# A change to a kernel

A Trainium2 kernel in Tile. Each change is traced through the code before it is run; then its result is given, and at the end why.

## The inputs

From the reference program:

~~~python
D_MODEL = 1024
BATCH = 1
SEQ = 1024
DEPTH = 2
GRID_W = 64
CTX_LEN = 256
EPS = 1e-6
N_BRANCH = 4
BRANCH_W = D_MODEL // 4
MLA_HEADS = 4
MLA_NOPE = 64
MLA_ROPE = 32
MLA_V = 64
MLA_QK = MLA_NOPE + MLA_ROPE
Q_LORA = 256
KV_LORA = 128
ROPE_THETA = 10000.0
Q_BLOCK = 128
S5_GROUP = 16
S5_GROUPS = BRANCH_W // S5_GROUP
S5_STATE = 64
LRU_BLOCKS = 4
LRU_BLOCK_W = BRANCH_W // LRU_BLOCKS
LRU_CONV = 4
LRU_C = 8.0
POOL_WINDOWS = (2, 4, 8, 16)
POOL_GROUP_W = BRANCH_W // len(POOL_WINDOWS)
OFF_KROPE = KV_LORA
OFF_S5 = OFF_KROPE + MLA_ROPE
OFF_LRU = OFF_S5 + BRANCH_W
OFF_CQ = OFF_LRU + BRANCH_W
OFF_POOL = OFF_CQ + Q_LORA
OFF_GATE = OFF_POOL + BRANCH_W
OFF_MERGE = OFF_GATE + N_BRANCH * BRANCH_W
IN_W = OFF_MERGE + N_BRANCH * D_MODEL
IN_SPLITS = (OFF_KROPE, OFF_S5, OFF_LRU, OFF_CQ, OFF_POOL, OFF_GATE, OFF_MERGE)
MEM_W = OFF_CQ
MEM_SPLITS = (OFF_KROPE, OFF_S5, OFF_LRU)
kernel_name = 'hybrid_mla_s5_rglru_pool_diffusion_block'
~~~

The reference program's inputs, by name, type and shape:

~~~text
x: float32 [1, 1024, 1024]
c: float32 [1, 1024]
ctx: float32 [1, 256, 1024]
c_ctx: float32 [1024]
w_ada: float32 [2, 1024, 3072]
b_ada: float32 [2, 3072]
norm_g: float32 [2, 1024]
w_in: float32 [2, 1024, 6304]
mla_q_norm: float32 [2, 256]
mla_kv_norm: float32 [2, 128]
mla_w_uq: float32 [2, 256, 384]
mla_w_ukv: float32 [2, 128, 512]
mla_q_gain: float32 [2, 96]
mla_k_gain: float32 [2, 96]
s5_a_re: float32 [2, 2, 16, 64]
s5_a_im: float32 [2, 2, 16, 64]
s5_log_dt: float32 [2, 2, 16]
s5_b_re: float32 [2, 2, 16, 64, 16]
s5_b_im: float32 [2, 2, 16, 64, 16]
s5_c_re: float32 [2, 2, 16, 16, 64]
s5_c_im: float32 [2, 2, 16, 16, 64]
s5_d: float32 [2, 256]
s5_w_glu: float32 [2, 256, 256]
lru_conv_w: float32 [2, 4, 256]
lru_conv_b: float32 [2, 256]
lru_lambda: float32 [2, 2, 256]
lru_w_a: float32 [2, 2, 4, 64, 64]
lru_b_a: float32 [2, 2, 256]
lru_w_x: float32 [2, 2, 4, 64, 64]
lru_b_x: float32 [2, 2, 256]
pool_w: float32 [2, 4, 64, 64]
pool_b: float32 [2, 256]
pool_scale: float32 [2, 256]
w_branch: float32 [2, 4, 256, 1024]
w_out: float32 [2, 1024, 1024]
~~~

## The kernel

This version passes the check below. Parts that the changes do not touch are left out, as marked.

~~~python
import math
from contextlib import ExitStack
from itertools import chain
import numpy as np
import concourse.bass as bass
import concourse.tile as tile
from concourse import mybir
F32 = mybir.dt.float32
F32R = mybir.dt.float32r
I32 = mybir.dt.int32
AF = mybir.ActivationFunctionType
ALU = mybir.AluOpType
AX = mybir.AxisListType
PSUM = bass.MemoryType.PSUM
DRAM = bass.MemoryType.DRAM
D = 1024
NK = 8
NCTX = 256
NLAT = 1024
NT = NCTX + NLAT
DEPTH = 2
EPS = 1e-6
HEADS = 4
QSCALE = 96.0 ** -0.5
CH = [(0, 256), (256, 512), (768, 512)]
SC = 192
MLA, S5B, LRUB, POOLB = 0, 1, 2, 3
ORDER = [POOLB, LRUB, MLA, S5B]
BSCALE = {MLA: 0.25, S5B: 0.0625, LRUB: 0.25, POOLB: 0.25}
V_BADA, V_G, V_QN, V_KVN, V_QG, V_KG, V_KRG = 0, 24, 32, 34, 35, 37, 38
V_D, V_CW, V_CB, V_LAM, V_BA, V_BX, V_PB, V_PS = 39, 41, 49, 51, 55, 59, 63, 65
NV = 67
def view(ap, *dims):
    total = int(np.prod(dims))
    ap = ap[:, 0:total]
    if len(dims) == 1:
        return ap
    names = "abcd"[:len(dims)]
    return ap.rearrange(f"p ({' '.join(names)}) -> p {' '.join(names)}", **dict(zip(names, dims)))
def bc(ap, shape):
    return ap.to_broadcast(shape)
def col3(ap):
    return ap.rearrange("p (a b) -> p a b", b=1)
class Net:
    def __init__(self, nc, tc, I, out, ctx):
        self.nc, self.tc, self.I, self.out = nc, tc, I, out
        self.uid = 0
        pool = lambda name, bufs, **kw: ctx.enter_context(tc.tile_pool(name=name, bufs=bufs, **kw))
        self.pk = pool("keep", 1)
        self.wraw, self.whl = pool("wraw", 2), pool("whl", 4)
        self.stream, self.chain = pool("stream", 3), pool("chain", 2)
        self.psg, self.pss, self.psm, self.psp = (
            pool(n, b, space=PSUM) for n, b in (("psg", 2), ("pss", 3), ("psm", 2), ("psp", 1)))
        self.dp = pool("dram", 1, space=DRAM)
    def name(self, s):
        self.uid += 1
        return f"{s}{self.uid}"
    def phase(self, name):
        return self.tc.tile_pool(name=self.name(name), bufs=1, reuse_waits="tile")
    def t(self, pool, tag, n, bufs=None, dt=F32):
        kw = {} if bufs is None else {"bufs": bufs}
        return pool.tile([128, n], dt, tag=tag, name=self.name(tag), **kw)
    def st(self, n=512):
        return self.stream.tile([128, 512], F32, tag="st", name=self.name("st"))[:, 0:n]
    def sc(self, n=512):
        return self.chain.tile([128, 512], F32, tag="sc", name=self.name("sc"))[:, 0:n]
    def ps(self):
        return self.psm.tile([128, 512], F32, tag="m", name=self.name("pm"))
    def pg(self):
        return self.psg.tile([128, 512], F32, tag="g", name=self.name("pg"))
    def pS(self):
        return self.pss.tile([128, 512], F32, tag="s", name=self.name("pS"))
    def pP(self):
        return self.psp.tile([128, 512], F32, tag="p", name=self.name("pP"))
    def dram(self, shape, nm):
        return self.dp.tile(list(shape), F32, name=self.name(nm))
    def dma(self, out, in_):
        self.nc.sync.dma_start(out=out, in_=in_)
    def hp(self, off=6000):
        return self.tc.high_priority(offset=off)
    def tt(self, out, a, b, op, eng=None):
        (eng or self.nc.vector).tensor_tensor(out=out, in0=a, in1=b, op=op)
    def stt(self, out, a, s, b, op0, op1):
        self.nc.vector.scalar_tensor_tensor(out=out, in0=a, scalar=s, in1=b, op0=op0, op1=op1)
    def ts(self, out, a, s1, s2, op0, op1, eng=None):
        kw = {} if op1 is None else {"op1": op1}
        (eng or self.nc.vector).tensor_scalar(out=out, in0=a, scalar1=s1, scalar2=s2, op0=op0, **kw)
    def act(self, out, a, func, bias=None, scale=1.0, accum=None):
        kw = {}
        if bias is not None:
            kw["bias"] = bias
        if accum is not None:
            kw["accum_out"] = accum
        self.nc.scalar.activation(out=out, in_=a, func=func, scale=scale, **kw)
    def mm(self, out, lhsT, rhs, start=True, stop=True):
        self.nc.tensor.matmul(out=out, lhsT=lhsT, rhs=rhs, start=start, stop=stop)
    def tr(self, out, in_, ident):
        self.nc.tensor.transpose(out=out, in_=in_, identity=ident)
    def rsqrt(self, y, v, t):
        self.ts(y.bitcast(I32), v.bitcast(I32), -0.5, 1597463007.0, ALU.mult, ALU.add)
        for _ in range(3):
            self.tt(t, y, y, ALU.mult)
            self.stt(t, t, -0.5, v, ALU.mult, ALU.mult)
            self.stt(y, t, 1.5, y, ALU.add, ALU.mult)
    def split(self, hi, lo, src, eng=None):
        self.act(hi, src, AF.Copy)
        self.tt(lo, src, hi.bitcast(F32), ALU.subtract, eng)
    def gain_split(self, hi, lo, src, gain):
        self.act(hi, src, AF.Identity, scale=gain)
        self.stt(lo, src, gain, hi.bitcast(F32), ALU.mult, ALU.subtract)
    def load_w(self, src, nk, small=False):
        m = src.shape[1] // nk
        out = []
        with self.hp():
            for i in range(0, nk * m, 512):
                n = min(512, nk * m - i)
                raw = self.wraw.tile([128, 512], F32, tag="wr", name=self.name("wr"))
                th, tl, w, kw = ("wph", "wpl", 256, {"bufs": 2}) if small else ("wh", "wl", 512, {})
                hi = self.whl.tile([128, w], F32R, tag=th, name=self.name(th), **kw)
                lo = self.whl.tile([128, w], F32R, tag=tl, name=self.name(tl), **kw)
                self.dma(raw[:, 0:n], src[:, i:i + n])
                self.split(hi[:, 0:n], lo[:, 0:n], raw[:, 0:n])
                out += [(hi[:, c:c + m], lo[:, c:c + m]) for c in range(0, n, m)]
        return out
    def gemm(self, ps, w, xh, xl):
        n, last = 0, len(w) * 3 - 1
        for k, (hi, lo) in enumerate(w):
            for a, b in ((lo, xh), (hi, xl), (hi, xh)):
                self.mm(ps, a, b(k), n == 0, n == last)
                n += 1
    def hgemm(self, w, ci, m=128, ps=None):
        s0, n = CH[ci]
        ps = self.pg() if ps is None else ps
        self.gemm(ps[0:m, 0:n], w, lambda k: self.Hh[:, k, s0:s0 + n], lambda k: self.Hl[:, k, s0:s0 + n])
        return ps[0:m, 0:n]
    def prologue(self):
        nc, I = self.nc, self.I
# ... lines 138 to 153 left out
        ms(k[32:64, 6:7], 0.0)
        self.ones, self.halfpi, self.halves, self.sgn = k[:, 0:1], k[:, 1:2], k[:, 2:4], k[:, 4:5]
        self.qmask = [k[:, 5:6], k[:, 6:7]]
        self.vec = []
        for l in range(DEPTH):
            a = self.t(pk, f"vec{l}", NV)
            self.dma(a, I["vec"][l])
            self.vec.append(a)
        self.mod = [view(self.t(pk, f"mod{l}", 48), 24, 2) for l in range(DEPTH)]
        cv, t = self.t(pk, "cv", 16), self.sc(16)
        self.dma(cv, I["cvec"])
        self.act(t, cv, AF.Tanh, scale=0.5)
        self.stt(cv, t, 1.0, cv, ALU.add, ALU.mult)
        ch = view(self.t(pk, "chl", 32, dt=F32R), 8, 4)
        self.split(ch[:, :, 0:2], ch[:, :, 2:4], view(cv, 8, 2))
        self.cact = ch
    def ada(self, l, c, bank):
        pt = bank()
        for k in range(NK):
            with self.hp():
                raw = self.wraw.tile([128, 512], F32, tag="wr", name=self.name("wa"))
                hi = self.whl.tile([128, 512], F32R, tag="wh", name=self.name("wah"))
                lo = self.whl.tile([128, 512], F32R, tag="wl", name=self.name("wal"))
                self.dma(raw, self.I["w_ada"][l, c, k])
                self.split(hi, lo, raw)
            for i, w in enumerate((lo, hi)):
                self.mm(pt[0:4], self.cact[:, k], w, k == 0 and i == 0, k == NK - 1 and i == 1)
            yield
        row = self.st()
        self.act(row[0:4], pt[0:4], AF.Copy)
        yield
        pq = bank()
        for i in range(4):
            self.tr(pq[:, 4 * i:4 * i + 4], row[0:4, 128 * i:128 * i + 128], self.ident[0:4, 0:4])
        self.ada_end(l, 4 * c, 4, pq)
        yield
    def ada_first(self, i, pool):
        for c in (i // 2, 2 + i // 2):
            cols = slice(256 * (i % 2), 256 * (i % 2) + 256)
            bank = self.pP()
            pt, pq = bank[0:4, 0:256], bank[:, 256:264]
            for k in range(0, NK, 2):
                raw, hi, lo = self.t(pool, "wa", 512, 8), self.t(pool, "wah", 512, 4, F32R), self.t(pool, "wal", 512, 4, F32R)
                self.dma(view(raw, 2, 256), self.I["w_ada"][0, c, k:k + 2].rearrange("k p n -> p k n")[:, :, cols])
                self.split(hi, lo, raw, self.nc.gpsimd if i > 0 and k < 4 else None)
                for d in range(2):
                    for w in (lo, hi):
                        self.mm(pt, self.cact[:, k + d], w[:, 256 * d:256 * d + 256], k + d == 0 and w is lo, k + d == NK - 1 and w is hi)
            row = self.st()
            self.act(row[0:4, 0:256], pt, AF.Copy)
            for t in range(2):
                self.tr(pq[:, 4 * t:4 * t + 4], row[0:4, 128 * t:128 * t + 128], self.ident[0:4, 0:4])
            self.ada_end(0, 4 * c + 2 * (i % 2), 2, pq)
    def ada_end(self, l, f, n, pq):
        col = lambda v: bc(col3(self.vec[l][:, v:v + n]), [128, n, 2])
        mo = self.mod[l][:, f:f + n]
        pq = view(pq, n, 4)
        self.stt(mo, pq[:, :, 0:2], 0.5, col(V_BADA + f), ALU.mult, ALU.add)
        self.stt(mo, pq[:, :, 2:4], 0.5, mo, ALU.mult, ALU.add)
        if 8 <= f < 16:
            self.stt(mo, mo, 1.0, col(V_G + f - 8), ALU.add, ALU.mult)
    def stats(self, ci, parts, pool, R):
        s0, n = CH[ci]
        nt = n // 128
        pt = self.ps()
        for t in range(nt):
            for i, p in enumerate(parts):
                self.mm(pt[:, t:t + 1], p[:, t * 128:(t + 1) * 128], self.ones, i == 0, i == len(parts) - 1)
        sm = self.t(pool, "nsm", 12, 3)
        v, y, w = sm[:, 0:nt], sm[:, 4:4 + nt], sm[:, 8:8 + nt]
        self.ts(v, pt[:, 0:nt], 1.0 / D, EPS, ALU.mult, ALU.add)
        self.rsqrt(y, v, w)
        yield
        rv = view(self.t(pool, "rv", 512), nt, 128)
        self.nc.vector.tensor_copy(out=rv, in_=bc(col3(y), [128, nt, 128]))
        pr = self.ps()
        for t in range(nt):
            self.tr(pr[:, t * 128:(t + 1) * 128], rv[:, t], self.ident)
        self.act(R[:, s0:s0 + n], pr[:, 0:n], AF.Copy)
        yield
    def build_h(self, l, ci, x, R, ks):
        s0, n = CH[ci]
        who = 1 if ci == 0 else 0
        for k in ks:
            tmp = self.st(n)
            A = self.mod[l][:, 8 + k, who:who + 1]
            B = self.mod[l][:, k, who:who + 1]
            hi = self.Hh[:, k, s0:s0 + n]
            self.stt(tmp, x[:, k], A, R[:, s0:s0 + n], ALU.mult, ALU.mult)
            self.act(hi, tmp, AF.Identity, bias=B)
            self.stt(self.Hl[:, k, s0:s0 + n], tmp, B, hi.bitcast(F32), ALU.add, ALU.subtract)
    def tok_sums(self, out, parts, ones):
        pt = self.pP()
        nt = parts[0].shape[1] // 128
        c = ones.shape[1]
        for t in range(nt):
            for i, p in enumerate(parts):
                self.mm(pt[:, t * c:(t + 1) * c], p[:, t * 128:(t + 1) * 128], ones, i == 0, i == len(parts) - 1)
        src = pt[:, 0:nt * c]
        if c > 1:
            src = src.rearrange("p (a b) -> p a b", b=c)
        self.nc.vector.tensor_copy(out=out, in_=src)
    def mla_in(self, l, pa):
        I, vec = self.I, self.vec[l]
        ckv = view(self.t(pa, "lat", 2 * NT, dt=F32R), 2, NT)
        kz = view(self.t(pa, "lat2", 2 * NT), 2, NT)
        m = {"sums": view(self.t(pa, "sums", 30), 3, 10), "ckv": ckv, "krT": kz[:, 0], "zg": kz[:, 1], "rope": self.t(pa, "rope", NT)}
        self.dma(m["rope"], I["rope"])
        sv = m["sums"]
        bank = iter([self.pg, self.pg, self.pS, self.pS, self.pS, self.ps])
        ws = [self.load_w(w, NK) for w in (I["w_in"][l, 0], I["w_kr"][l])]
        for part, ci in [(0, 1), (1, 1), (0, 0), (1, 0), (0, 2), (1, 2)] if l > 0 else [(p, ci) for p in range(2) for ci in (1, 2, 0)]:
            s0, n = CH[ci]
            cols = slice(s0, s0 + n)
            ps = self.hgemm(ws[part], ci, 64 if part else 128, next(bank)())
            sq = self.sc(n)
            with self.hp():
                if part == 0:
                    self.gain_split(ckv[:, 0, cols], ckv[:, 1, cols], ps, vec[:, V_KVN:V_KVN + 1])
                    self.act(sq, ps, AF.Square)
                else:
                    self.stt(m["krT"][0:64, cols], ps, vec[0:64, V_KRG:V_KRG + 1], m["rope"][0:64, cols], ALU.mult, ALU.mult)
                    self.act(sq[0:32], ps[0:32], AF.Square)
            rows = 32 if part else 128
            self.tok_sums(sv[:, part, s0 // 128:(s0 + n) // 128], [sq[0:rows]], self.ones[0:rows])
        return m
    def mla_kv(self, l, m, pa):
        nc, I, vec = self.nc, self.I, self.vec[l]
        sv, ckv, krT, zg = m["sums"], m["ckv"], m["krT"], m["zg"]
        sel = self.t(pa, "sel", 128)
        (knh, knl), (wvh, wvl) = self.load_w(I["w_ukv"][l], 2)
        self.dma(sel[0:64], I["sel"])
        st = self.t(pa, "mst", 192)
        rkv, r2, tmp = st[:, 0:10], st[:, 10:20], st[:, 20:30]
        zk, rkh = (st[:, a:a + 40].rearrange("p (t h) -> p t h", h=4) for a in (32, 72))
        z2r = st[:, 112:192].rearrange("p (t h r) -> p t h r", h=4, r=2)
# ... lines 290 to 294 left out
        for s0, n in CH:
            ps = self.pS()[:, 0:n]
            self.mm(ps, sel[0:64], krT[0:64, s0:s0 + n])
            self.act(rb[:, s0:s0 + n], ps, AF.Copy)
        for pr in range(2):
            for s0, n in CH:
                ps = self.pS()[:, 0:n]
                wp = slice(pr * 128, pr * 128 + 128)
                self.gemm(ps, [(knh[:, wp], knl[:, wp])], lambda k: ckv[:, 0, s0:s0 + n], lambda k: ckv[:, 1, s0:s0 + n])
                sq = self.sc(n)
                self.act(sq, ps, AF.Square)
                self.act(zg[:, s0:s0 + n], ps, AF.Identity, scale=vec[:, V_KG:V_KG + 1])
                self.tok_sums(zk[:, s0 // 128:(s0 + n) // 128, 2 * pr:2 * pr + 2], [sq], self.halves)
            z2, rk2 = (a[:, :, 2 * pr:2 * pr + 2] for a in (zk, rkh))
            sn2 = z2r[:, :, 2 * pr, :]
# ... lines 310 to 317 left out
            for a in range(2):
                h = 2 * pr + a
                no, ro = (slice(0, 64), slice(64, 128)) if a == 0 else (slice(64, 128), slice(0, 64))
                for s0, n in CH:
                    nt, t0 = n // 128, s0 // 128
                    kb = view(self.t(pa, "kb", 512, 2), nt, 2, 64)
                    src = z2r[:, t0:t0 + nt, h].rearrange("p t (r c) -> p t r c", c=1)
                    self.act(kb, bc(src, [128, nt, 2, 64]), AF.Copy)
                    ps = self.pS()
                    for t in range(nt):
                        self.tr(ps[:, t * 128:(t + 1) * 128], kb[:, t].rearrange("p a b -> p (a b)"), self.ident)
                    o = self.sc(n)
# ... lines 330 to 341 left out
    def cq_in(self, l, m, lat, pa):
# ... lines 343 to 345 left out
        for f in range(2):
            w = self.load_w(self.I["w_in"][l, 1 + f], NK)
            for ci in lat:
                s0, n = CH[ci]
                ps = self.hgemm(w, ci)
                sq = self.sc(n)
                with self.hp():
                    self.gain_split(m["cq"][0][:, f, s0:s0 + n], m["cq"][1][:, f, s0:s0 + n], ps, vec[:, V_QN + f:V_QN + f + 1])
                    self.act(sq, ps, AF.Square)
                self.tok_sums(cqs[:, f, s0 // 128:(s0 + n) // 128], [sq], self.ones)
        t0 = CH[lat[0]][0] // 128
        self.tt(sv[:, 2, t0:], cqs[:, 0, t0:], cqs[:, 1, t0:], ALU.add)
    def mla_q(self, l, m, lat, pa):
        I, vec, sv, (cqh, cql), rope = self.I, self.vec[l], m["sums"], m["cq"], m["rope"]
# ... lines 360 to 363 left out
        for h in range(HEADS):
# ... lines 365 to 369 left out
            for ci in lat:
                s0, n = CH[ci]
                ps = self.pS()[:, 0:n]
                self.gemm(ps, w[a::2], lambda f: cqh[:, f, s0:s0 + n], lambda f: cql[:, f, s0:s0 + n])
                sq, q = self.sc(n), self.sc(n)
                self.act(sq, ps, AF.Square)
                self.act(q[no], ps[no], AF.Identity, scale=qg[no])
                self.stt(q[ro], ps[ro], qg[ro], rope[ro, s0:s0 + n], ALU.mult, ALU.mult)
                self.tok_sums(qv[:, 0, s0 // 128:(s0 + n) // 128, h:h + 1].rearrange("p a b -> p (a b)"), [sq], self.qmask[a])
                self.dma(m["qD"][h][:, s0:s0 + n], q)
        z, y, w = qv[:, 0, t0:], qv[:, 1, t0:], qv[:, 2, t0:]
        nt = 10 - t0
        self.ts(tmp[:, t0:], sv[:, 2, t0:], EPS / 256, EPS * EPS, ALU.mult, ALU.add)
        self.ts(z, z, 1.0 / 96, None, ALU.mult, None)
        self.tt(z, z, bc(col3(tmp[:, t0:]), [128, nt, 4]), ALU.add)
        self.rsqrt(y, z, w)
        self.ts(z, y, QSCALE, None, ALU.mult, None)
        m["scale"] = qv[:, 0]
    def attention(self, m, lat, oD, pt_):
        nc = self.nc
        scale = m["scale"]
        for h in range(HEADS):
# ... lines 392 to 400 left out
            for q0 in starts:
# ... lines 402 to 407 left out
                for b in range(2):
                    P, sm = self.t(pt_, "P", NT, 4), self.t(pt_, "sm", 12, 4)
                    Ps.append(P)
                    cs = list(range(0, nk, 512))
                    mx3, su3 = sm[:, 0:len(cs)], sm[:, 4:4 + len(cs)]
                    mx, nb, su, rs = sm[:, 3:4], sm[:, 8:9], sm[:, 9:10], sm[:, 10:11]
                    Ss = []
                    for i, c0 in enumerate(cs):
                        n = min(512, nk - c0)
                        S = self.pS()[:, 0:n]
                        Ss.append(S)
                        for j, (a, k) in enumerate(((1, 0), (0, 1), (0, 0))):
                            self.mm(S, qt[:, a, b * 128:(b + 1) * 128], kt[:, k, c0:c0 + n], j == 0, j == 2)
                        nc.vector.tensor_reduce(out=mx3[:, i:i + 1], in_=S, axis=AX.X, op=ALU.max)
                    nc.vector.tensor_reduce(out=mx, in_=mx3, axis=AX.X, op=ALU.max)
                    sc = scale[:, q0 // 128 + b, h:h + 1]
                    self.ts(nb, mx, sc, -1.0, ALU.mult, ALU.mult)
                    for i, c0 in enumerate(cs):
                        n = min(512, nk - c0)
                        self.act(P[:, c0:c0 + n], Ss[i], AF.Exp, bias=nb, scale=sc, accum=su3[:, i:i + 1])
# ... lines 428 to 432 left out
                for kp in range(npair):
                    T = self.ps()
                    for i in range(2):
                        for b in range(2):
                            c = (2 * kp + i) * 128
                            self.tr(T[:, (2 * i + b) * 128:(2 * i + b + 1) * 128], Ps[b][:, c:c + 128], self.ident)
                    pt = view(self.t(pt_, "pt", 1024, 3, F32R), 2, 512)
                    self.split(pt[:, 0], pt[:, 1], T)
                    for i in range(2):
                        k = 2 * kp + i
                        for j in range(2):
                            self.mm(po[:, 0:256], vt[:, k], pt[:, j, i * 256:(i + 1) * 256], k == 0 and j == 0, k == 2 * npair - 1 and j == 1)
                for b in range(2):
                    self.tr(po[0:64, 256 + 128 * b:384 + 128 * b], rn[:, b], self.ident)
# ... lines 447 to 451 left out
    def lru_in(self, l, pa):
        vec, out = self.vec[l], []
        segs = [(0, 256, 0), (256, 1024, 259)]
        for f in range(2):
            w = self.load_w(self.I["w_in"][l, 3 + f], NK)
            xp = self.t(pa, "xp", 1312, 2)
            for c in (0, 258, 259, 1285):
# ... lines 459 to 466 left out
            for s0, n, p0 in segs:
# ... lines 468 to 470 left out
                for k in range(1, 4):
                    self.stt(o, xp[:, p0 + k:p0 + k + n], cw(k), o, ALU.mult, ALU.add)
            out.append(xl)
        return out
    def lru(self, l, xls, oD, outs, pa, pr):
        nc, I, vec = self.nc, self.I, self.vec[l]
        sp = self.t(pa, "lsp", 36)
        lam = vec[:, V_LAM:V_LAM + 4]
        e, z, z2, acc, p4, m4 = (sp[:, 4 * i:4 * i + 4] for i in range(6))
        hba = sp[:, 24:32]
        self.stt(e, lam, -1.0, lam, ALU.mult, ALU.max)
# ... lines 482 to 485 left out
        self.tt(z2, z, z, ALU.mult)
        nc.vector.memset(acc, 1.0 / 17)
        for d in (15, 13, 11, 9, 7, 5, 3, 1):
            self.tt(acc, acc, z2, ALU.mult)
            self.ts(acc, acc, 1.0 / d, None, ALU.add, None)
        self.tt(acc, acc, z, ALU.mult)
        self.ts(z2, lam, -1.0, 0.0, ALU.mult, ALU.max)
        self.stt(acc, acc, 2.0, z2, ALU.mult, ALU.add)
        self.ts(p4, acc, 4.0, None, ALU.mult, None)
        self.ts(m4, acc, -4.0, None, ALU.mult, None)
        self.ts(hba, vec[:, V_BA:V_BA + 8], 0.5, None, ALU.mult, None)
        wg = self.t(pa, "wg", 1024)
        self.dma(wg, I["w_lru"][l])
        wgv = view(wg, 2, 2, 2, 128)
        for f in range(2):
            xl = xls[f]
            y = self.t(pr, "ly", NT)
            for d in range(2):
# ... lines 504 to 506 left out
                for s0, n in CH:
                    for g, dst in ((0, tr), (1, ti)):
                        ps = self.ps()[:, 0:n]
                        self.mm(ps, wgv[:, d, g, f], xl[:, s0:s0 + n])
                        self.act(dst[:, s0:s0 + n], ps, AF.Tanh, bias=hba[:, 4 * g + c:4 * g + c + 1], scale=0.5)
                self.act(a, tr, AF.Exp, bias=col(m4), scale=col(m4))
                self.act(th, tr, AF.Tanh, bias=col(p4), scale=col(p4))
                self.act(tr, a, AF.Square)
                self.stt(th, tr, 1.0, th, ALU.add, ALU.mult)
                self.act(th, th, AF.Sqrt, scale=0.25)
# ... lines 517 to 529 left out
    def pool_in(self, l, lat, pa):
        out = []
        for f in range(2):
            w = self.load_w(self.I["w_in"][l, 5 + f], NK)
            xp = self.t(pa, "xp", 1312, 2)
            for c, n in ((0, 8), (264, 16), (1304, 8)):
                self.nc.gpsimd.memset(xp[:, c:c + n], 0.0)
            for ci in lat:
# ... lines 538 to 540 left out
                with self.hp():
                    self.act(xp[:, off:off + n], ps, AF.Copy)
            out.append(xp)
        return out
    def pool(self, l, xps, oD, lat, pa, pr):
        nc, I, vec = self.nc, self.I, self.vec[l]
# ... lines 547 to 551 left out
        segs = [(0, 256, 8)] if 0 in lat else []
        segs.append((256, 1024, 280))
        W = 1312
        b = 0 if 0 in lat else 272
        g = nc.gpsimd
        for f in range(2):
# ... lines 558 to 579 left out
            for ci in lat:
                s0, n = CH[ci]
                ps = self.ps()[:, 0:n]
                self.mm(ps, wp[:, f * 128:(f + 1) * 128], p[:, s0:s0 + n])
                o = p[:, s0:s0 + n]
                self.act(o, ps, AF.Identity, scale=vec[:, V_PS + f:V_PS + f + 1], bias=bs[:, f:f + 1])
                self.dma(oD[f][:, s0:s0 + n], o)
    def s5_in(self, l, pr):
        uF, uD = self.dram((256, 8, SC), "uF"), self.dram((16, 8, 16, SC), "uD")
        for f in range(2):
            w = self.load_w(self.I["w_in"][l, 7 + f], NK)
            sv = view(self.t(pr, f"l{3 + f}", 8 * SC), 8, SC)
            for ci in range(3):
# ... lines 593 to 600 left out
            for g in range(8):
                self.dma(uD[8 * f + g].rearrange("s i c -> i s c"), sv[16 * g:16 * g + 16])
        return uF, uD
    def cmul(self, o_re, o_im, a_re, a_im, b_re, b_im, t1, t2, eng=None):
        self.tt(t1, a_re, b_re, ALU.mult, eng)
        self.tt(t2, a_im, b_im, ALU.mult, eng)
        self.tt(o_re, t1, t2, ALU.subtract, eng)
        self.tt(t1, a_re, b_im, ALU.mult, eng)
        self.tt(t2, a_im, b_re, ALU.mult, eng)
        self.tt(o_im, t1, t2, ALU.add, eng)
    def s5_head(self, l, p5):
        nc, I = self.nc, self.I
# ... lines 613 to 616 left out
        are, aim, ldt, dt, mag, th, r, t1, t2, sn, cs, abr, abi, u_r, u_i, den, x1 = (sm[:, 16 * i:16 * i + 16] for i in range(17))
# ... lines 618 to 664 left out
        F_, B_ = slice(0, 64), slice(64, 128)
        for i, src in enumerate((pr, pi)):
            v.tensor_copy(out=ao[F_, i], in_=src[F_, :, 0:8][:, :, ::-1])
            v.tensor_copy(out=ao[B_, i], in_=src[B_, :, 0:8])
# ... lines 669 to 679 left out
        for (w_r, w_i), last in (((un[:, 0, :, 0:17], un[:, 1, :, 0:17]), 16), ((un[:, 0, :, 17:29], un[:, 1, :, 17:29]), 11)):
# ... lines 681 to 685 left out
            for k in (1, 2, 4, 8):
                c = min(k, last - k)
                q1, q2 = (tp[:, 128 * i:128 * i + 16 * c].rearrange("p (g t) -> p g t", t=c) for i in range(2))
                self.cmul(w_r[:, :, k + 1:k + 1 + c], w_i[:, :, k + 1:k + 1 + c], w_r[:, :, 1:c + 1], w_i[:, :, 1:c + 1],
                          bc(w_r[:, :, k:k + 1], [128, 16, c]), bc(w_i[:, :, k:k + 1], [128, 16, c]), q1, q2)
        return {"ao": ao, "un": un, "fr": fr, "fi": fi, "rho": rho}
    def s5(self, l, uF, uD, oD, lat, p5):
        nc, I = self.nc, self.I
# ... lines 694 to 697 left out
        F_, B_ = slice(0, 64), slice(64, 128)
        ctx_out = 0 in lat
        c0 = 0 if ctx_out else 32
        G = 2
        n = G * SC
        mats = I["s5p"][l][:, 48:1072].rearrange("p (k g i) -> p k g i", k=4, g=16)
        for q in range(16 // G):
# ... lines 705 to 725 left out
            wcv = view(wc, 2, G, 16, 8).rearrange("p k g i t -> p k g t i")
            for i, (x, y, z, w_, op, dst) in enumerate(((0, bbr, 1, bbi, ALU.subtract, rqr), (0, bbi, 1, bbr, ALU.add, rqi))):
                self.tt(m1, e4(x), b4(y), ALU.mult, g)
                self.tt(m2, e4(z), b4(w_), ALU.mult)
# ... lines 730 to 737 left out
            self.tt(wcv[:, 1], m2, m1, ALU.subtract)
            pt = self.pS()
            for gg in range(G):
                for k in range(2):
                    self.tr(view(pt, G, 2, 128)[:, gg, k], ev[:, k, gg].rearrange("p t i -> p (t i)"), self.ident)
            self.act(wb, pt, AF.Copy)
            pt = self.pS()
            pv = view(pt, 2, G, 16)
            for gg in range(G):
                for w_ in range(2):
                    for i, (src, c_) in enumerate(((rqr, cre), (rqi, nci))):
                        self.mm(pv[:, w_, gg], src[:, gg, 8 * w_:8 * w_ + 8].rearrange("p t i -> p (t i)"), c_[:, gg], i == 0, i == 1)
            gt = self.t(p5, "y12", 64)
            self.act(gt, pt[:, 0:64], AF.Copy)
            gD = self.dram((256, 32), "s5g")
            self.dma(gD.rearrange("(w p) c -> p w c", w=2), view(gt, 2, 32))
# ... lines 754 to 774 left out
            for gg in range(G):
                ps = view(self.pS(), 2, SC)
                for k in range(2):
                    self.mm(ps[:, k], wbv[:, gg, k], u[:, gg])
                self.act(xv[:, :, gg], ps, AF.Copy)
            m1, m2 = view(tm, 2, G, SC)[:, 0], view(tm, 2, G, SC)[:, 1]
# ... lines 781 to 788 left out
            for k in range(2):
                for gg in range(G):
# ... lines 791 to 793 left out
                    v.tensor_tensor_scan(out=b[B_][:, ::-1], data0=decay[B_], data1=a[B_][:, ::-1], initial=0.0,
                                         op0=ALU.mult, op1=ALU.add)
            for k, op in enumerate((ALU.add, ALU.subtract)):
                self.tt(m1, xv[:, k], dr, ALU.mult)
                self.tt(m2, xv[:, 1 - k], di, ALU.mult, g)
# ... lines 799 to 808 left out
            for gg in range(G):
                ps = self.pS()[:, c0:160]
                self.mm(ps, wkv[:, gg], u[:, gg, c0:160], True, False)
                self.mm(ps, wcm[:, 0, gg], rv[:, 0, gg, c0:160], False, False)
                self.mm(ps, wcm[:, 1, gg], rv[:, 1, gg, c0:160], False, True)
                self.act(yo[:, gg, c0:160], ps, AF.Copy)
            self.dma(yD[gs].rearrange("g p c -> p g c")[:, :, c0:160], yo[:, :, c0:160])
            yield
        yield from self.s5_out(l, uF, yD, oD, lat, p5)
    def s5_out(self, l, uF, yD, oD, lat, p5):
# ... lines 819 to 822 left out
        for ci in lat:
# ... lines 824 to 826 left out
            for f in range(2):
# ... lines 828 to 832 left out
                self.stt(o.rearrange("p (c s) -> p s c", s=8), uv, vec[:, V_D + f:V_D + f + 1], yv[:, ::-1], ALU.mult, ALU.add)
                self.act(t, o, AF.Square)
                self.ts(t, t, 0.044715, 1.0, ALU.mult, ALU.add)
                self.tt(t, t, o, ALU.mult)
# ... lines 837 to 840 left out
            for f in range(2):
                ps = self.pS()[:, 0:n]
                for k in range(2):
                    self.mm(ps, wg[:, k, f * 128:(f + 1) * 128], gv[:, k], k == 0, k == 1)
                t = self.sc(n)
                self.act(t, ps, AF.Tanh, scale=0.25)
                self.stt(t, t, 1.0, gv[:, f], ALU.add, ALU.mult)
                self.dma(oD[f][:, s0:s0 + n], t)
    def gate(self, l, b, f, lat, gD):
        w = self.load_w(self.I["w_in"][l, 9 + 2 * b + f], NK)
        for ci in lat:
            s0, n = CH[ci]
            ps = self.hgemm(w, ci)
            t = self.st(n)
            with self.hp():
                self.act(t, ps, AF.Tanh, scale=0.5)
                self.stt(t, t, 1.0, ps, ALU.add, ALU.mult)
                self.dma(gD[f][:, s0:s0 + n], t)
    def logits(self, l, b, j, lat, tD, bg):
        w = self.load_w(self.I["w_in"][l, 17 + 8 * b + j], NK)
        for ci in lat:
            s0, n = CH[ci]
            ps = self.hgemm(w, ci)
            t = self.st(n)
            with self.hp():
                self.act(t, ps, AF.Tanh, scale=0.5)
                self.dma(tD[j][:, s0:s0 + n], t)
            next(bg, None)
    def merge(self, l, lat, oD, gD, tD, pc, s5):
        nc, I = self.nc, self.I
        y = [self.t(pc, f"y{j}", NT) for j in range(NK)]
        bv = view(self.t(pc, "b", 4 * NT, 1, F32R), 4, NT)
        bh, bl = bv[:, 0:2], bv[:, 2:4]
        ada = chain.from_iterable(self.ada(*a, self.pP) for a in ([(0, 4), (0, 5)] + [(1, c) for c in range(6)] if l == 0 else []))
        for bi, b in enumerate(ORDER):
# ... lines 876 to 878 left out
            for ci in lat:
                s0, n = CH[ci]
                for f in range(2):
                    with self.hp(2000):
                        o, gt = (self.stream.tile([128, 512], F32, tag="og", name=self.name("og"), bufs=2)[:, 0:n] for _ in range(2))
# ... lines 884 to 886 left out
                        self.split(bh[:, f, s0:s0 + n], bl[:, f, s0:s0 + n], o)
            for j in range(NK):
                if bi > 0:
                    w = self.load_w(I["w_in"][l, 17 + 8 * b + j], NK)
                else:
                    a0 = CH[lat[0]][0]
                    self.dma(y[j][:, a0:], tD[j][:, a0:])
                wp = self.load_w(I["w_branch"][l, b, j], 2, True)
                for ci in lat if j < NK - 1 else [1] + [c for c in lat if c != 1]:
                    s0, n = CH[ci]
                    if bi > 0:
# ... lines 898 to 910 left out
                    if bi > 0:
                        next(ada, None)
                        next(s5, None)
                    if b == S5B and ci == 2:
                        next(ada, None)
                        next(ada, None)
        for _ in ada:
            pass
        with self.hp():
            for ci in [1] + [c for c in lat if c != 1]:
                s0, n = CH[ci]
                for k in range(NK):
                    self.split(self.Hh[:, k, s0:s0 + n], self.Hl[:, k, s0:s0 + n], y[k][:, s0:s0 + n])
    def next_h(self, l, xs, acc, pd):
        R = self.t(pd, "R", NT)
        for cis in ((1, 0), (2,)):
            st = [self.stats(ci, [acc[ci]], pd, R) for ci in cis]
            for _ in range(2):
                for g in st:
                    next(g)
                yield
            for ci in cis:
                for k in range(0, NK, 4):
                    self.build_h(l, ci, xs[ci], R, range(k, k + 4))
                    yield
            yield None
    def out_proj(self, l, groups, xsrc, pd, xs, acc, bg):
        last = l == DEPTH - 1
        for grp in groups:
            if not last:
                for ci in grp:
                    n = CH[ci][1]
                    xs[ci], acc[ci] = view(self.t(pd, f"x{ci}", 8 * n), 8, n), self.t(pd, f"acc{ci}", n)
            for j in range(NK):
                w = self.load_w(self.I["w_out"][l, j], NK)
                for ci in grp:
                    s0, n = CH[ci]
                    c = 1 if ci == 0 else 0
                    with self.hp(2000):
                        x0 = self.stream.tile([128, 512], F32, tag="og", name=self.name("ox"), bufs=2)[:, 0:n]
                        self.dma(x0, xsrc[:, j, s0:s0 + n])
                    ps = self.hgemm(w, ci)
                    x = x0 if last else xs[ci][:, j]
                    with self.hp():
                        self.stt(x, ps, self.mod[l][:, 16 + j, c:c + 1], x0, ALU.mult, ALU.add)
                        if last:
                            self.dma(self.out[:, j, s0 - NCTX:s0 - NCTX + n], x)
                        elif j == 0:
                            self.act(acc[ci], x, AF.Square)
                        else:
                            sq = self.sc(n)
                            self.act(sq, x, AF.Square)
                            self.tt(acc[ci], acc[ci], sq, ALU.add, self.nc.gpsimd)
                if grp is groups[-1] and 0 < j < NK - 1:
                    next(bg, None)
            if not last:
                for ci in grp:
                    s0, n = CH[ci]
                    if ci > 0:
                        self.dma(self.x1D[:, :, s0:s0 + n], xs[ci])
    def layer(self, l):
        tc = self.tc
        lat = [0, 1, 2] if l < DEPTH - 1 else [1, 2]
        oD = {b: self.dram((2, 128, NT), "oD") for b in ORDER}
        gD = {b: self.dram((2, 128, NT), "gD") for b in ORDER}
        with self.phase("pr") as pr, self.phase("pa") as pa:
            m = self.mla_in(l, pa)
            self.mla_kv(l, m, pa)
            uF, uD = self.s5_in(l, pr)
            xl = self.lru_in(l, pa)
            self.lru(l, xl, oD[LRUB], lat, pa, pr)
            self.cq_in(l, m, lat, pa)
            self.mla_q(l, m, lat, pa)
            xp = self.pool_in(l, lat, pa)
            gates = ((b, f) for b in ORDER for f in range(2))
            for _ in self.pool(l, xp, oD[POOLB], lat, pa, pr):
                b, f = next(gates)
                self.gate(l, b, f, lat, gD[b])
        with self.phase("p5") as p5:
            with self.phase("pt") as pt_:
                self.attention(m, lat, oD[MLA], pt_)
            for b, f in gates:
                self.gate(l, b, f, lat, gD[b])
            s5 = self.s5(l, uF, uD, oD[S5B], lat, p5)
            tD = self.dram((NK, 128, NT), "tD")
            for j in range(NK):
                self.logits(l, ORDER[0], j, lat, tD, s5)
            with self.phase("pc") as pc:
                self.merge(l, lat, oD, gD, tD, pc, s5)
    def run(self):
        I = self.I
        self.prologue()
        self.x1D = self.dram((128, 8, NT), "x1")
        pd_ = self.phase("pd")
        pd = pd_.__enter__()
        xs = {}
        with self.tc.tile_pool(name="wa", bufs=1, reuse_waits="tile") as wa:
            self.ada_first(0, wa)
            for ci in (1, 2, 0):
                s0, n = CH[ci]
                xs[ci] = view(self.t(pd, f"x{ci}", 8 * n), 8, n)
                for k in (0, 4):
                    self.dma(xs[ci][:, k:k + 4], I["xT"][:, k:k + 4, s0:s0 + n])
            R = self.t(pd, "R", NT)
            for ci in (1, 2, 0):
                n = CH[ci][1]
                a = self.t(pd, "acc", 512, 2)[:, 0:n]
                for k in range(NK):
                    sq = a if k == 0 else self.t(pd, "sq", 512, 2)[:, 0:n]
                    self.act(sq, xs[ci][:, k], AF.Square)
                    if k > 0:
                        self.tt(a, a, sq, ALU.add)
                for _ in self.stats(ci, [a], pd, R):
                    pass
                if ci:
                    self.ada_first(ci, wa)
            for ci in (1, 2, 0):
                self.build_h(0, ci, xs[ci], R, (0, 1))
            for i in range(1, 4):
                if i > 2:
                    self.ada_first(i, wa)
                for ci in (1, 2, 0):
                    self.build_h(0, ci, xs[ci], R, (2 * i, 2 * i + 1))
        for l in range(DEPTH):
            if l > 0:
                for _ in h:
                    pass
            pd_.__exit__(None, None, None)
            self.layer(l)
            pd_ = self.phase("pd")
            pd = pd_.__enter__()
            if l < DEPTH - 1:
                xs, acc = {}, {}
                h = self.next_h(l + 1, xs, acc, pd)
                self.out_proj(l, [[1, 0], [2]], I["xT"] if l == 0 else self.x1D, pd, xs, acc, h)
            else:
                self.out_proj(l, [[1], [2]], I["xT"] if l == 0 else self.x1D, pd, {}, {}, iter(()))
        pd_.__exit__(None, None, None)
def mixer_kernel(nc, tc, I, out):
    with ExitStack() as ctx:
        Net(nc, tc, I, out, ctx).run()
def _rope_table():
    t = np.arange(NLAT)
    inv = (np.float32(10000.0) ** (-np.arange(8, dtype=np.float32) / np.float32(8))).astype(np.float32)
    row = (t // 64).astype(np.float32)[:, None] * inv
    col = (t % 64).astype(np.float32)[:, None] * inv
    out = np.ones((64, NT), np.float32)
    out[32:64, :NCTX] = 0.0
    for i, ang in ((0, row), (16, col)):
        c, s = np.cos(ang).T, np.sin(ang).T
        out[i:8 + i, NCTX:] = c
        out[8 + i:16 + i, NCTX:] = c
        out[32 + i:40 + i, NCTX:] = -s
        out[40 + i:48 + i, NCTX:] = s
    return np.concatenate([out, out], 0)
_PARTNER = np.array([i + 8 if i % 16 < 8 else i - 8 for i in range(32)])
def _edge_table():
    out = np.zeros((128, 66), np.float32)
    e = out[:, :64].reshape(128, 2, 4, 8)
    for f in range(2):
        for half in range(2):
            w = (2, 4, 8, 16)[2 * f + half]
            rows = slice(64 * half, 64 * half + 64)
            out[rows, 64 + f] = 1.0 / w
            for si, n in enumerate((NCTX, NLAT)):
                t = np.arange(n)
                cnt = np.clip(t + w // 2, 0, n) - np.clip(t - w // 2, 0, n)
                e[rows, f, 2 * si] = 1.0 / cnt[:8]
                e[rows, f, 2 * si + 1] = 1.0 / cnt[-8:]
    return out
def _kt(w):
    k, m = w.shape
    return w.reshape(k // 128, 128, m).transpose(1, 0, 2).reshape(128, -1)
def _cols(w):
    k, m = w.shape
    return w.reshape(k // 128, 128, m // 128, 128).transpose(2, 1, 0, 3).reshape(m // 128, 128, k)
def _fv(v):
    return v.reshape(-1, 128).T
def _blockdiag(w):
    out = np.zeros((128, 128), np.float32)
    out[:64, :64] = w[0]
    out[64:, 64:] = w[1]
    return out
def _layout(a):
    L = {}
# ... lines 1096 to 1108 left out
    for l in range(DEPTH):
        wi = a["w_in"][l]
        ckv, kr, s5, lru, cq, pool = (wi[:, s:s + n] for s, n in
                                      ((0, 128), (128, 32), (160, 256), (416, 256), (672, 256), (928, 256)))
        out["w_in"].append(_cols(np.concatenate([ckv, cq, lru, pool, s5, wi[:, 1184:]], 1)))
        out["w_kr"].append(_kt(np.concatenate([kr, kr[:, _PARTNER]], 1)))
        out["w_ada"].append(a["w_ada"][l].reshape(8, 128, 6, 512).transpose(2, 0, 1, 3))
        qg, kg = a["mla_q_gain"][l], a["mla_k_gain"][l]
        qr = [qg[64:], qg[64:][_PARTNER]]
        qg = np.stack([np.concatenate([qg[:64]] + qr), np.concatenate(qr + [qg[:64]])], 1)
        kgn = np.concatenate([kg[:64], kg[:64]])
        krg = np.concatenate([kg[64:], kg[64:][_PARTNER], np.ones(64, np.float32)])
        two = lambda w: np.concatenate([_fv(w[0]), _fv(w[1])], 1)
        out["vec"].append(np.concatenate(
            [_fv(a["b_ada"][l]), _fv(a["norm_g"][l]), _fv(a["mla_q_norm"][l]), _fv(a["mla_kv_norm"][l]),
             qg, kgn[:, None], krg[:, None], _fv(a["s5_d"][l]),
# ... lines 1125 to 1127 left out
        ukv = a["mla_w_ukv"][l].reshape(128, 4, 128)
        out["w_ukv"].append(np.concatenate([ukv[:, :, :64].reshape(128, 256), ukv[:, :, 64:].reshape(128, 256)], 1))
        uq = a["mla_w_uq"][l].reshape(256, 4, 96)
        no, ro = uq[:, :, :64], np.concatenate([uq[:, :, 64:], uq[:, :, 64:][:, :, _PARTNER]], 2)
        uq = np.stack([np.concatenate([no, ro][::1 - 2 * (h % 2)], 2)[:, h] for h in range(4)], 1)
        out["w_uq"].append(uq.reshape(2, 128, 2, 256).transpose(2, 1, 0, 3).reshape(2, 128, 512))
        out["w_lru"].append(np.concatenate(
            [_blockdiag(a[n][l, d, 2 * f:2 * f + 2]) for d in range(2) for n in ("lru_w_a", "lru_w_x") for f in range(2)], 1))
        out["w_pool"].append(np.concatenate([_blockdiag(a["pool_w"][l, 2 * f:2 * f + 2]) for f in range(2)], 1))
        out["w_glu"].append(_kt(a["s5_w_glu"][l]))
        out["w_branch"].append(np.stack([_cols(a["w_branch"][l, b]) for b in range(4)]))
        out["w_out"].append(_cols(a["w_out"][l]))
        dp = lambda w: w.transpose(0, 2, 1).reshape(128, 16)
        mats = [dp(a["s5_a_re"][l]), dp(a["s5_a_im"][l]), np.repeat(a["s5_log_dt"][l], 64, 0).reshape(2, 64, 16).reshape(128, 16)]
        for n in ("s5_b_re", "s5_b_im"):
            mats.append(a[n][l].transpose(0, 2, 1, 3).reshape(128, 256))
        for n in ("s5_c_re", "s5_c_im"):
            mats.append(a[n][l].transpose(0, 3, 1, 2).reshape(128, 256))
        out["s5p"].append(np.concatenate(mats, 1))
    for k, v in out.items():
        L[k] = np.stack(v)
    return {k: np.ascontiguousarray(v, dtype=np.float32) for k, v in L.items()}
def kernel(**inputs):
    import concourse.bacc as bacc
    from concourse.bass_utils import run_bass_kernel_spmd
    arrays = _layout({k: np.asarray(v) for k, v in inputs.items()})
    nc = bacc.Bacc("TRN2", target_bir_lowering=False, num_devices=1)
    I = {k: nc.dram_tensor(f"in_{k}", v.shape, mybir.dt.from_np(v.dtype), kind="ExternalInput").ap() for k, v in arrays.items()}
    out = nc.dram_tensor("out_y", (128, 8, NLAT), F32, kind="ExternalOutput").ap()
    with tile.TileContext(nc) as tc:
        mixer_kernel(nc, tc, I, out)
    r = run_bass_kernel_spmd(nc, [{f"in_{k}": v for k, v in arrays.items()}], core_ids=[0])
    y = np.asarray(r.results[0]["out_y"])
    return np.ascontiguousarray(y.transpose(1, 0, 2).reshape(D, NLAT).T)[None]
~~~

## The check

Each version is built for the chip and then run in the instruction-level simulator with its race detector on. The run must end, and the outputs must be finite and agree with the reference within bounds. A version can fail by a data race, a semaphore race, a deadlock, NaN or inf, wrong values, a read of memory that it has not written, or a refusal by the build. The simulator fills memory that was never written with NaN and refuses most reads of bytes that still belong to an earlier tile. Tile gives a tile its slot at its first write; tiles of one tag take their slots in the order in which the code first writes them, while other ready work may be reordered; a deadlock over slots is found when the kernel is built.

## Change 1, to the kernel above

~~~diff
--- before.py
+++ after.py
@@ -212,13 +212,13 @@
         self.stt(mo, pq[:, :, 2:4], 0.5, mo, ALU.mult, ALU.add)
         if 8 <= f < 16:
             self.stt(mo, mo, 1.0, col(V_G + f - 8), ALU.add, ALU.mult)
-    def stats(self, ci, parts, pool, R):
+    def stats(self, ci, parts, pool, R, np_=1):
         s0, n = CH[ci]
         nt = n // 128
         pt = self.ps()
-        for t in range(nt):
-            for i, p in enumerate(parts):
-                self.mm(pt[:, t:t + 1], p[:, t * 128:(t + 1) * 128], self.ones, i == 0, i == len(parts) - 1)
+        for i, p in enumerate(parts):
+            for t in range(nt):
+                self.mm(pt[:, t:t + 1], p[:, t * 128:(t + 1) * 128], self.ones, i == 0 and t == 0, i == np_ - 1 and t == nt - 1)
         sm = self.t(pool, "nsm", 12, 3)
         v, y, w = sm[:, 0:nt], sm[:, 4:4 + nt], sm[:, 8:8 + nt]
         self.ts(v, pt[:, 0:nt], 1.0 / D, EPS, ALU.mult, ALU.add)
@@ -231,6 +231,11 @@
             self.tr(pr[:, t * 128:(t + 1) * 128], rv[:, t], self.ident)
         self.act(R[:, s0:s0 + n], pr[:, 0:n], AF.Copy)
         yield
+    def square(self, x, pool):
+        n = x.shape[1]
+        sq = self.t(pool, "sq", 512, 2)[:, 0:n]
+        self.act(sq, x, AF.Square)
+        return sq
     def build_h(self, l, ci, x, R, ks):
         s0, n = CH[ci]
         who = 1 if ci == 0 else 0
@@ -1014,21 +1019,11 @@
             R = self.t(pd, "R", NT)
             for ci in (1, 2, 0):
                 n = CH[ci][1]
-                a = self.t(pd, "acc", 512, 2)[:, 0:n]
-                for k in range(NK):
-                    sq = a if k == 0 else self.t(pd, "sq", 512, 2)[:, 0:n]
-                    self.act(sq, xs[ci][:, k], AF.Square)
-                    if k > 0:
-                        self.tt(a, a, sq, ALU.add)
-                for _ in self.stats(ci, [a], pd, R):
+                for _ in self.stats(ci, (self.square(xs[ci][:, k], pd) for k in range(NK)), pd, R, NK):
                     pass
-                if ci:
-                    self.ada_first(ci, wa)
-            for ci in (1, 2, 0):
                 self.build_h(0, ci, xs[ci], R, (0, 1))
             for i in range(1, 4):
-                if i > 2:
-                    self.ada_first(i, wa)
+                self.ada_first(i, wa)
                 for ci in (1, 2, 0):
                     self.build_h(0, ci, xs[ci], R, (2 * i, 2 * i + 1))
         for l in range(DEPTH):
~~~

### Trace

1. The diff, hunk by hunk.
   - `stats` signature: gains `np_=1`.
   - `stats` loops: the part loop becomes outer and the token-tile loop inner. Start becomes `i == 0 and t == 0` and stop becomes `i == np_ - 1 and t == nt - 1`. The target is one tile `pt` of psm tag "m" (one PSUM bank, 2 slots), columns 0..nt-1.
   - New method `square`: allocates pool tag "sq", [128,512], 2 slots, and writes it with an ACT Square.
   - `run`: the accumulator "acc" and the vector adds go. `stats` now gets a generator of eight squares and `NK`.
   - `run`: `build_h(0, ci, ..., (0, 1))` moves into the per-ci loop. `ada_first(1)` and `ada_first(2)` move out of it into the `range(1, 4)` loop.

2. Python level of the generator. `enumerate(parts)` pulls one square at a time, so the emission is square 0, its matmuls, square 1, its matmuls, and so on. `len(parts)` is gone, so a generator is acceptable, and `np_` = 8 supplies the count. The generator's body reads `ci` and `xs` lazily, but `for _ in self.stats(...)` exhausts `stats` before `ci` advances. `x.shape[1]` is taken on `xs[ci][:, k]`, a [128, n] slice: n = 512, or 256 for ci=0. Names and shapes agree.

3. Matmul flags for ci=1, n=512, nt=4. Trip i=0: t=0 has start True, and t=1, 2, 3 have start False. Trip i=4: all False. Trip i=7: t=3 has stop True. Question: do columns 1..3 add onto NaN or onto an old tile's data in that bank? The lhsT has 128 columns, so the output covers partitions 0..127, all four quadrants. The Trainium skill's PSUM page says a start matmul clears the bits of the whole 2 KiB bank on the quadrants it writes, and a matmul without start overwrites where the bit is clear. It also lists this exact idiom, with disjoint columns, as working. So t=0 clears columns 1..3 too. Matmul (0,1) overwrites column 1 and sets its bit, and (1,1) then adds. Each column ends as the sum over eight k of the 128-row sums, which is the sum over 1024 features.

4. Question: can the start matmul run after another column's first matmul and wipe its bit? Matmuls (0,0) and (0,1) read the same square, become ready together and are written in that order. The write of column 0 is also the first write that gives `pt` its slot. Same-bank TensorE pairs keep queue order under Tile, and the PSUM page says matmuls start and complete in program order. Matmul (1,0) overlaps (0,0) in column 0 and follows it. The start is therefore first in the bank.

5. Question: does an unclosed stop on columns 0..2 matter? The PSUM page says the last flag has no observable effect. The vector read `self.ts(v, pt[:, 0:nt], ...)` depends on every matmul into those columns, so it comes after all 32 writes. No other tile holds the bank while `pt` lives.

6. Last ci in the loop: ci=0, n=256, nt=2. Starts: only (0,0). Stop: (7,1). Columns 0..1 are read by `pt[:, 0:nt]`. The slices `p[:, 0:128]` and `p[:, 128:256]` lie within the 256 columns written by ACT, so no unwritten byte of the 512-wide tile is read.

7. Other caller: `next_h` passes `[acc[ci]]` with the default `np_` = 1. Then i=0 only: t=0 starts, t=nt-1 stops, and the columns between overwrite on clear bits. Two generators for cis (1, 0) take two psm slots, one bank each, so one start cannot clear the other's bits. That count of `ps()` tiles is unaltered.

8. Slots of "sq". Square 0 takes slot 0 and square 1 takes slot 1. Square 2 needs square 0's four matmuls to be finished; those need only `pt`, which already has a bank. Across ci=1 to ci=2, square 8 waits for the matmuls of square 6. In psm: `pt` of ci=1, `pr` of ci=1, then `pt` of ci=2 reusing the first bank after its `ts` read. Every wait points backward in program order. ACT writing while PE reads is a plain tile dependency that Tile orders.

9. Operands of the sums: fp32 square as lhsT in SBUF, `self.ones` [128,1] as rhs, PSUM fp32 out. The kinds and shapes are legal for TensorE; the memset of `ones` is in lines left out. ACT reads SBUF and writes SBUF at fp32. Space falls by the two "acc" tiles of 2 KiB, and nothing is added.

10. Moved reads: `build_h(0, ci, ..., (0, 1))` reads `mod[:, 8+k]`, `mod[:, k]` and `R[:, s0:s0+n]`.
    - `ada_first(0)` ran before: c=0 writes f=0,1 and c=2 writes f=8,9, exactly k=0,1.
    - `R` for that ci is written by the ACT copy at the end of the exhausted `stats`. No other segment of `R` is touched.
    - `i=1`: f = 2,3 and 10,11, before `build_h` of k=2,3.
    - `i=2`: c=1 gives 4,5 and c=3 gives 12,13, before k=4,5.
    - `i=3`: 6,7 and 14,15, before k=6,7.

    The gain step `8 <= f < 16` is taken for 8, 10, 12 and 14. All are covered.

11. Shared stream slots. `row` in `ada_first` and `tmp` in `build_h` share "st", three slots. The sequence is now two rows, six temporaries (three ci by two k), two rows, six temporaries. The first row of `ada_first(1)` waits for a temporary of `build_h(0, ...)`, which waits on `R` and `mod` columns 0, 1, 8 and 9. Those rely on psm and on `ada_first(0)`, never on the psp bank that `ada_first(1)` holds. The question of a cycle between psp and "st" closes there.

12. Wa-pool tags are requested in the same i order (0, 1, 2, 3), and the GpSimd choice `i > 0 and k < 4` is unaltered. GpSimd reads and writes SBUF only in that split. Removing the vector adds takes away only accesses to "acc"; no later line in `run` reads it, since `out_proj` makes its own `acc{ci}`.

13. Left-out lines (in `prologue`, `load_w` and others) are not altered and do not decide this. The riskiest new access is the start-less first matmul into columns 1..3 of `pt`. It is closed by `i == 0 and t == 0` being the first matmul in the bank, which clears all its bits. The remaining doubt is a builder check on groups without their own start. The forecast is that the version runs to the end with matching values.

Verdict before the run: it passes the check (chance of passing: 88 in 100).

### Result

The version passed the check.

## Why change 1 passed

A near version deadlocked:

~~~text
DeadlockException: Deadlock detected!
Tile wr316_1458 (needed by I-1461, InstDMACopy from kernel.py::78) is waiting for a slot of tag 'wr' of pool 'wraw' (bufs=2); all of that tag's slots are held by wr306_1357, wr309_1363.
Tile wh307_1358 (needed by I-1361, InstActivation from kernel.py::94) is waiting for a slot of tag 'wh' of pool 'whl' (bufs=4); all of that tag's slots are held by wh204_816, wh207_822, wh210_828, wh232_1038.
Tile sq49_232 (needed by I-233, InstActivation from kernel.py::94) is waiting for a slot of tag 'sq' of pool 'pd12' (bufs=4); all of that tag's slots are held by sq45_224, sq46_226, sq47_228, sq48_230.
[cut]
~~~

From that version to this one:

~~~diff
--- before.py
+++ after.py
@@ -213,11 +213,11 @@
         if 8 <= f < 16:
             self.stt(mo, mo, 1.0, col(V_G + f - 8), ALU.add, ALU.mult)
-    def stats(self, ci, parts, pool, R):
+    def stats(self, ci, parts, pool, R, np_=1):
         s0, n = CH[ci]
         nt = n // 128
         pt = self.ps()
-        for t in range(nt):
-            for i, p in enumerate(parts):
-                self.mm(pt[:, t:t + 1], p[:, t * 128:(t + 1) * 128], self.ones, i == 0, i == len(parts) - 1)
+        for i, p in enumerate(parts):
+            for t in range(nt):
+                self.mm(pt[:, t:t + 1], p[:, t * 128:(t + 1) * 128], self.ones, i == 0 and t == 0, i == np_ - 1 and t == nt - 1)
         sm = self.t(pool, "nsm", 12, 3)
         v, y, w = sm[:, 0:nt], sm[:, 4:4 + nt], sm[:, 8:8 + nt]
@@ -232,4 +232,9 @@
         self.act(R[:, s0:s0 + n], pr[:, 0:n], AF.Copy)
         yield
+    def square(self, x, pool):
+        n = x.shape[1]
+        sq = self.t(pool, "sq", 512, 2)[:, 0:n]
+        self.act(sq, x, AF.Square)
+        return sq
     def build_h(self, l, ci, x, R, ks):
         s0, n = CH[ci]
@@ -1015,10 +1020,5 @@
             for ci in (1, 2, 0):
                 n = CH[ci][1]
-                parts = []
-                for k in range(NK):
-                    sq = self.t(pd, "sq", 512, 4)[:, 0:n]
-                    self.act(sq, xs[ci][:, k], AF.Square)
-                    parts.append(sq)
-                for _ in self.stats(ci, parts, pd, R):
+                for _ in self.stats(ci, (self.square(xs[ci][:, k], pd) for k in range(NK)), pd, R, NK):
                     pass
                 self.build_h(0, ci, xs[ci], R, (0, 1))
~~~

The easiest place to break is the two-slot "sq" tag holding eight squares per `ci`. It holds because `for i, p in enumerate(parts):` is outer and `parts` is a generator: each square's matmuls (four at n=512) come before the next square is requested. Square 2 therefore waits only for square 0's matmuls, which wait on nothing later.

The near version made all eight squares first, in four slots, and ran `for t in range(nt):` outside. Square 0's last read, at t=3, followed the t=0 matmul of square 7 in the same bank. Square 7 needed a slot that square 0's group still held. The message shows this: `sq49_232` waits while `sq45_224` to `sq48_230` hold all four slots. The `wr` and `wh` waits are likely downstream.

The loop swap opens a second risk, closed by `i == 0 and t == 0`. By the Trainium skill's PSUM page, a start clears the written-bits of the whole bank on the quadrants it writes. With the old flag `i == 0`, on a chip, by that page, starts at t=1..3 would clear column 0's bit and its next part would overwrite the sum (not run). With one start, each column's first matmul overwrites, and later ones add.

On a chip. No chip run of this version is shown, and a pass in the simulator leaves that open.

The trace in hindsight. Step 8 decided the slot question: matmuls of square 0 free its slot before square 2 is needed. Steps 3 and 4 decided the values. The recounts hold: 32 matmuls at n=512, one start at (0,0), one stop at (7,3); for ci=0 the stop is (7,1). Two details are false, without effect on the verdict: step 13 counts `load_w` among the functions with left-out lines, but it is printed in full, and step 12 says that removing the vector adds takes away only accesses to "acc", though each add also read an "sq" tile. The result settles the doubt in step 13: no builder check refused columns without their own start. Step 13 names the start-less columns as the riskiest access and not the "sq" slots, though step 8 had closed those. Step 9 left the memset of `ones` to unseen lines, without effect on the verdict.

To carry over. When a reduction over more tiles than its tag has slots is reordered, check that each tile's last reader comes before any reader of a tile needing its slot; when columns of one PSUM bank then accumulate interleaved on the same quadrants, check that only the first matmul in that bank on those quadrants carries start.
